# A change to a kernel

A Trainium2 kernel in raw Bass. Each change is traced through the code before it is run; then its result is given, and at the end why.

## The inputs

From the reference program:

~~~python
D_MODEL = 1024
BATCH = 1
SEQ = 512
DEPTH = 1
GRID_W = 64
N_MEM = 256
D_HYENA = 512
HYENA_GROUPS = 8
HYENA_ORDER = 2
SHORT_CONV = 3
FILTER_BANDS = 16
FILTER_EMB = 1 + 2 * FILTER_BANDS
FILTER_FF = 64
DECAY_TARGET = 1e-2
FAST_DECAY_PCT = 0.3
SLOW_DECAY_PCT = 1.5
N_Q_HEADS = 8
N_KV_HEADS = 2
HEAD_DIM = 64
D_ATTN = N_Q_HEADS * HEAD_DIM
D_KV = N_KV_HEADS * HEAD_DIM
Q_BLOCK = 128
ROPE_THETA = 10000.0
D_MIX = D_HYENA + D_ATTN
D_IN = (HYENA_ORDER + 1) * D_HYENA + D_ATTN + 2 * D_KV
MEM_HEADS = 4
MEM_HEAD_DIM = 128
D_MEM_ATTN = MEM_HEADS * MEM_HEAD_DIM
N_GROUPS = 4
EXPERTS_PER_GROUP = 4
N_EXPERTS = N_GROUPS * EXPERTS_PER_GROUP
TOP_K = 2
D_EXPERT = 512
EPS = 1e-6
kernel_name = 'hybrid_hyena_gqa_hmoe_encoder'
~~~

The reference program's inputs, by name, type and shape:

~~~text
x: float32 [1, 512, 1024]
mem: float32 [1, 256, 1024]
norm_mix: float32 [1, 1024]
w_in: float32 [1, 1024, 2304]
hyena_short_w: float32 [1, 3, 1536]
hyena_short_b: float32 [1, 1536]
filt_w1: float32 [1, 33, 64]
filt_b1: float32 [1, 64]
filt_w2: float32 [1, 64, 64]
filt_b2: float32 [1, 64]
filt_w3: float32 [1, 64, 2048]
filt_sin_freq: float32 [1, 2, 64]
hyena_skip: float32 [1, 2, 512]
attn_q_norm: float32 [1, 64]
attn_k_norm: float32 [1, 64]
out_norm_hyena: float32 [1, 512]
out_norm_attn: float32 [1, 512]
w_out: float32 [1, 1024, 1024]
norm_xattn: float32 [1, 1024]
norm_mem: float32 [1, 1024]
w_q_mem: float32 [1, 1024, 512]
w_k_mem: float32 [1, 1024, 512]
w_v_mem: float32 [1, 1024, 512]
mem_q_norm: float32 [1, 128]
mem_k_norm: float32 [1, 128]
w_o_mem: float32 [1, 512, 1024]
norm_moe: float32 [1, 1024]
w_router_grp: float32 [1, 1024, 4]
b_router_grp: float32 [1, 4]
w_router_exp: float32 [1, 1024, 16]
b_router_exp: float32 [1, 16]
w_gate: float32 [1, 16, 1024, 512]
w_up: float32 [1, 16, 1024, 512]
w_down: float32 [1, 16, 512, 1024]
~~~

## The kernel

This version passes the check below. Parts that the changes do not touch are left out, as marked.

~~~python
from contextlib import ExitStack
import numpy as np
import concourse.bass as bass
from concourse import mybir
F32 = mybir.dt.float32
F32R = mybir.dt.float32r
I32 = mybir.dt.int32
ALU = mybir.AluOpType
ACT = mybir.ActivationFunctionType
AX = mybir.AxisListType
P = 128
T, D = 512, 1024
# ... lines 13 to 15 left out
CH = 512
CT = CH // P
# ... lines 18 to 43 left out
NCOLS = _at
# ... lines 45 to 52 left out
def psum_jobs():
# ... lines 54 to 56 left out
    def spec(o, f):
        return [("spec", o, f, c) for c in range(4)]
    jobs += [("mk", j) for j in range(MT)] + [("hT", 0, k) for k in range(KT)] + filt(0, range(4))
    jobs += [("mv", j) for j in range(MT)]
    jobs += spec(0, 0) + filt(1, (0, 1)) + spec(0, 1) + filt(1, (2, 3))
    jobs += [("u", c) for c in range(4)] + [("l1", 0)] + spec(1, 0) + spec(1, 1)
    jobs += [("zT", 0, k) for k in range(4)] + [("u", c) for c in range(4, 8)] + [("l1", 1)]
    for o in range(2):
        jobs += ([("zT", o, k) for k in range(4)] if o else []) + [("fwd", o, f, c) for f in range(2) for c in range(4)]
        jobs += [("u", c) for c in range(8, 12)] if o == 0 else [(key, i) for key in ("q", "kv") for i in range(TT)]
# ... lines 67 to 71 left out
    for s in range(-2, n):
# ... lines 73 to 78 left out
        if s in HR_STEPS:
            jobs += [("hr", HR_STEPS.index(s))]
# ... lines 81 to 95 left out
def build(nc, a, out, xn_dram, y_dram):
    with ExitStack() as ctx:
        base = nc.sbuf_base + (-nc.sbuf_base) % 64
        used = []
        def at(name, kb, shape, dt=F32):
            return nc.alloc_sbuf_tensor_at(name, shape, dt, offset=base + int(kb * KB))
# ... lines 102 to 104 left out
        w_hi = [at(f"w_hi{s}", 12 + 4 * s, [P, 1024], F32R) for s in range(NSLOT)]
        sum_diff1 = at("sum_diff1", 24, [P, 2, 4, CH])
        qkv = at("qkv", 24, [P, TT, 768])
        rope_tmp = at("rope_tmp", 36, [P, 640])
        mk = at("mk", 40, [P, MT, 512])
        mv = at("mv", 44, [P, MT, 512])
        hT_hi = at("hT_hi", 48, [P, KT, T], F32R)
        hT_lo = at("hT_lo", 64, [P, KT, T], F32R)
        hT = at("hT", 48, [P, KT, T])
        memT_hi = at("memT_hi", 80, [P, KT, NM], F32R)
        memT_lo = at("memT_lo", 88, [P, KT, NM], F32R)
        w3 = [at("w3_sum", 96, [P, 2, CH]), at("w3_diff", 100, [P, 2, CH])]
        x_in = at("x_in", 120, [P, TT, D])
        mem_raw = at("mem_raw", 136, [P, MT, D])
        w1 = at("w1", 144, [FB, FF])
        w2 = at("w2", 144.5, [FF, FF])
        zemb = at("zemb", 146, [FB, T])
        a1 = at("a1", 148, [FF, T])
        a2 = at("a2", 150, [P, T])
        u = at("u", 80, [P, 12, T])
        dft = at("dft", 104, [P, 2, 4, HALF])
        idft = at("idft", 112, [P, 2, 4, HALF])
        spec = at("spec", 120, [P, 2, 2, 4, CH])
        decay = at("decay", 152, [P, 4, CH])
        zt = at("zt", 152, [P, 4, CH])
        q_sq = at("q_sq", 152, [P, TT, 512])
        ep = at("ep", 160, [P, 4, CH])
        mlp_arg = at("mlp_arg", 172, [FF, T])
        mlp_k = at("mlp_k", 174, [FF, T])
        l1sum = [at("l1sum0", 168, [P, CH]), at("l1sum1", 170, [P, CH])]
        fabs = [at("fabs0", 172, [P, 2, CH]), at("fabs1", 140, [P, 2, CH])]
        ab = at("ab", 168, [P, 4, CH])
# ... lines 137 to 143 stand in the diff
        kT = at("kT", 88, [P, NKV, 2, T], F32R)
        v_hi = at("v_hi", 192, [P, TT, NKV * HD], F32R)
        v_lo = at("v_lo", 194, [P, TT, NKV * HD], F32R)
        mkT = at("mkT", 168, [P, MH, NM])
        x2 = at("x2", 120, [P, TT, D])
        yT_hi = at("yT_hi", 136, [P, KT, T], F32R)
        yT_lo = at("yT_lo", 64, [P, KT, T], F32R)
        att = at("att", 152, [P, TT, 512])
        pr = at("pr", 48, [P, NPR, T])
        pT_hi = at("pT_hi", 56, [P, NPR, T], F32R)
        pT_lo = at("pT_lo", 72, [P, NPR, T], F32R)
        att_sq = at("att_sq", 172, [P, 512])
        inv_wide = at("inv_wide", 176, [P, TT, CT, 2, HD])
        o_sq = at("o_sq", 184, [P, TT, 512])
        y_sq = at("y_sq", 176, [P, CT, CH])
        xn = at("xn", 80, [P, TT, D])
        mq = at("mq", 152, [P, TT, 512])
        mqT = at("mqT", 160, [P, MH, T])
        mpT = at("mpT", 176, [P, MH, MT, T])
        moT_hi = at("moT_hi", 104, [P, MH, T], F32R)
        moT_lo = at("moT_lo", 112, [P, MH, T], F32R)
        slot = [at(f"slot{s}", 16 * s, [P, 4096]) for s in range(6)]
        e_hi = [at(f"e_hi{j}", 96 + 4 * j, [P, 1024], F32R) for j in range(NHI)]
        e_lo = [at(f"e_lo{s}", 16 * s, [P, 4096], F32R) for s in range(6)]
        hg = [at(f"hg{q}", 136 + 4 * q, [P, D]) for q in range(2)]
        hgT_hi = at("hgT_hi", 144, [P, KT * P], F32R)
        hgT_lo = at("hgT_lo", 148, [P, KT * P], F32R)
        sg = at("sg", 152, [P, FE])
        ga = at("ga", 154, [P, FE])
        gaT_hi = at("gaT_hi", 156, [P, FE], F32R)
        gaT_lo = at("gaT_lo", 158, [P, FE], F32R)
        eo = [at(f"eo{q}", 160 + 4 * q, [P, D]) for q in range(2)]
# ... lines 176 to 187 left out
        cols = at("cols", 196, [P, NCOLS])
# ... lines 189 to 194 left out
        small = at("small", 203, [P, 400])
        banks = [ctx.enter_context(nc.psum_tensor(f"bank{b}", [P, 512], F32)) for b in range(8)]
        def sem(name):
            return ctx.enter_context(nc.semaphore(name))
        jobs = psum_jobs()
        number, place, uses = {}, {}, [0] * 8
        turn, first_s = 0, jobs.index(("S", 0))
# ... lines 202 to 204 left out
                b = 6 + j[1] % 2
            else:
                number[j] = len(number)
                span = 6 if first_s <= n <= last_s else 8
                b, turn = turn % span, (turn + 1) % span
            place[j] = (b, uses[b])
            uses[b] += 1
        filled = sem("psum_filled")
        freed = [sem(f"bank{b}_freed") for b in range(8)]
        def bank(job):
            return banks[place[job][0]]
        def wait_filled(eng, job):
            eng.wait_ge(filled, number[job] + 1)
        def free(ins, job):
            ins.then_inc(freed[place[job][0]], 1)
        def wait_freed(eng, job):
            eng.wait_ge(freed[place[job][0]], place[job][1] + 1)
        def open_bank(pe, job):
            b, use = place[job]
            if use:
                pe.wait_ge(freed[b], use)
        ld = {k: sem(f"ld_{k}") for k in ("x", "mem", "cols", "rows", "rope", "ident", "mats", "iota", "w12", "w3", "zemb", "decay",
                                          "dft", "idft", "x2", "g_moe", "wr")}
        ld_back = [sem(f"rows_back{i}") for i in range(TT)]
        ring_ld = [sem(f"ring_ld{s}") for s in range(NSLOT)]
        s_wh = sem("weight_hi_ready")
        s_wl = sem("weight_lo_ready")
        ring_used = sem("ring_used")
        s_hi = sem("hi_ready")
        s_xn = sem("xn_ready")
        s_arg = sem("mlp_arg_ready")
        s_sin = sem("mlp_sin_done")
# ... lines 237 to 247 stand in the diff
        s_rms = sem("rms_ready")
        s_ms = sem("head_sums_ready")
        s_hrms = sem("head_rms_ready")
        s_abs = sem("filt_abs_ready")
        s_rope = sem("rope_ready")
        s_qhi = sem("q_hi_ready")
        s_qlo = sem("q_lo_ready")
        s_khi = sem("k_hi_ready")
        s_klo = sem("k_lo_ready")
        s_vhi = sem("v_hi_ready")
        s_vlo = sem("v_lo_ready")
        s_phi = sem("probs_hi_ready")
        s_hrec = sem("hyena_inverse_ready")
        s_hwide = sem("hyena_inverse_wide")
        s_qinv = sem("qk_norms_ready")
        s_mkn = sem("mk_normed")
        s_ysq = sem("y_square_ready")
        s_qsq = sem("q_square_ready")
        s_max = sem("score_max_ready")
        s_exp = sem("exp_done")
        s_att = sem("att_normed")
        s_yh = sem("y_hyena_ready")
        s_mqn = sem("mq_normed")
        s_mnorm = sem("mem_probs_ready")
        s_gq = sem("gq_scaled")
        s_asq = sem("probs_used")
        s_osq = sem("out_square_ready")
        s_store = sem("xn_stored")
        s_r1 = sem("route_group_logits")
        s_r2 = sem("route_group_exp")
        s_r3 = sem("route_expert_diff")
        s_r4 = sem("route_expert_exp")
# ... lines 280 to 305 left out
        def col(name, i=0, n=P):
            c = COLS[name] + i
            return cols[0:n, c:c + 1]
# ... lines 309 to 349 left out
        def _(sp_):
# ... lines 351 to 354 left out
            sp_.dma_start(cols[:], a["cols"]).then_inc(ld["cols"], 16)
# ... lines 356 to 403 left out
            nb = sp_.value_load(e_tab[0:1, 31:32], min_val=0, max_val=MAXB - NE) + NE
            def expert_load(b, q, c):
                e = sp_.value_load(e_tab[0:1, bass.ds(b, 1)], min_val=0, max_val=NE - 1)
                sp_.wait_ge(s_used, (count(b - 2, 3), count(b - 2, 7), count(b - 1, 11))[c])
                sp_.sem_inc(waited_sp, 1)
                s = 3 * q + c
                sp_.dma_start(slot_view(s), views[c][:, bass.ds(e, 1)].rearrange("p e t n -> p (e t) n"))\
                    .then_inc(w_ld[s], 16)
            for b, q, c in ((2, 0, 0), (2, 0, 1), (3, 1, 0), (3, 1, 1), (2, 0, 2)):
                expert_load(b, q, c)
            with sp_.Fori(4, nb, 2) as b:
                for q in range(2):
                    expert_load(b + q, q, 0)
                    expert_load(b + q, q, 1)
                    expert_load(b + q - 1, 1 - q, 2)
            expert_load(nb - 1, 1, 2)
            sp_.wait_ge(s_used, count(nb, 3))
            sp_.sem_inc(waited_sp, 1)
            for q in range(2):
                sp_.wait_ge(s_sc[q], nb * 8)
            for i in range(TT):
                for r in range(2):
                    sp_.dma_start(y_back[:, r, i, :], y_dram[r * T + i * P:r * T + (i + 1) * P, :])\
                        .then_inc(ld_back[i], 16)
            for i in range(TT):
                sp_.wait_ge(s_fin, 2 * (i + 1))
                sp_.dma_start(out[0, i * P:(i + 1) * P, :], x2[:, i, :]).then_inc(s_out, 16)
            sp_.wait_ge(s_out, 16 * TT)
        @block.gpsimd
        def _(pool):
            steps = [0]
            def link(ins):
# ... lines 436 to 468 stand in the diff
            for i in range(TT):
                pool.wait_ge(s_xn, TT + 3 + i + 1)
                pool.dma_start(xn_dram[i * P:(i + 1) * P, :], xn[:, i, :]).then_inc(s_store, 16)
            pool.wait_ge(s_rec, 1)
            pool.wait_ge(s_store, 16 * TT)
            pool.wait_ge(s_tab, 1)
            def meta(b, q):
                if not isinstance(b, int) or b >= 2:
                    pool.wait_ge(s_oa, b - 1)
                    pool.wait_ge(s_sc[q], (b - q) * 8)
                pool.tensor_copy(meta_i[:, q, 0:1], rec_sb[:, bass.ds(b, 1), 1:2].rearrange("p b c -> p (b c)"))
                pool.tensor_copy(meta_g[:, q, :], rec_sb[:, bass.ds(b, 1), 2:3].rearrange("p b c -> p (b c)"))\
                    .then_inc(s_meta, 1)
            def gather(b, q):
                if not isinstance(b, int) or b >= 2:
                    pool.wait_ge(s_t, 2 * b - 2)
                pool.tensor_copy(gather_i[:, q, :], rec_sb[:, bass.ds(b, 1), 0:1].rearrange("p b c -> p (b c)"))\
                    .then_inc(s_gi, 1)
                pool.wait_ge(s_gi, b + 1)
                pool.sem_inc(waited_pool, 1)
                pool.indirect_dma_start(hg[q][:], None, xn_dram,
                                        bass.IndirectOffsetOnAxis(ap=gather_i[:, q, :], axis=0)).then_inc(s_gath[q], 16)
            def scatter(b, q):
                pool.wait_ge(s_oa, b + 1)
                pool.wait_ge(s_meta, b + 1)
                if not isinstance(b, int) or b >= 1:
                    pool.wait_ge(s_sc[1 - q], (b + q) * 8)
                pool.sem_inc(waited_pool, 1)
                pool.indirect_dma_start(y_dram, bass.IndirectOffsetOnAxis(ap=meta_i[:, q, 0:1], axis=0),
                                        eo[q][:], None).then_inc(s_sc[q], 16)
            gather(0, 0)
# ... lines 500 to 508 left out
                gather(b + 2, 0)
                scatter(b - 1, 1)
                meta(b + 1, 1)
                gather(b + 3, 1)
                scatter(b, 0)
            scatter(nb - 1, 1)
            for q in range(2):
                pool.wait_ge(s_gath[q], (nb + 2) * 8)
        @block.scalar
        def _(act):
            steps = [0]
            def link(ins):
                steps[0] += 1
                ins.then_inc(achain, 1)
                act.wait_ge(achain, steps[0])
            def sine(j, dst):
                act.wait_ge(s_arg, j + 1)
                act.activation(dst[:], mlp_arg[:], ACT.Sin).then_inc(s_sin, 1)
            fb_flat = at("junk", 192, [P, D])[:]
            eps = small[:, 395:396]
            def rms(src, first, n, count):
                for i in range(n):
                    act.activation(fb_flat, src[:, i, :], ACT.Square, accum_out=small[:, first + i:first + i + 1])\
                        .then_inc(s_sq, 1)
                    act.wait_ge(s_sq, count - n + i + 1)
                act.activation(small[:, 16 + first:16 + first + n], small[:, first:first + n], ACT.Sqrt,
                               bias=eps, scale=1.0 / D).then_inc(s_rms, 1)
            act.wait_ge(ld["cols"], 16)
            link(act.activation(eps, col("token"), ACT.Copy, scale=0.0, bias=EPS))
            def abs_pair(o, t):
                wait_freed(act, ("filt", o, t, 0))
                wait_freed(act, ("filt", o, t, 1))
# ... lines 541 to 553 stand in the diff
                               scale=1.0 / width).then_inc(s_hrms, 1)
            def weight_hi(lo, n):
                for m in range(lo, lo + n):
                    act.wait_ge(ring_ld[m % NSLOT], 16 * (m // NSLOT + 1))
                    if m >= NSLOT:
                        wait_used(act, m - NSLOT)
                    act.activation(w_hi[m % NSLOT][:], w_raw[m % NSLOT][:], ACT.Copy).then_inc(s_wh, 1)
            def split_hi(job, dst, scale=1.0):
                wait_filled(act, job)
                act.activation(dst, bank(job)[:], ACT.Copy, scale=scale).then_inc(s_hi, 1)
            def centre_tap(lo):
                for c in range(lo, lo + 4):
                    job = ("u", c)
                    wait_filled(act, job)
                    act.activation(u[:, c, :].rearrange("p (two m) -> p two m", two=2),
                                   bank(job)[:].rearrange("p (m two) -> p two m", two=2), ACT.Identity,
                                   bias=col("short_b", c), scale=col("short_w", 12 + c)).then_inc(s_conv, 1)
            def evac(key, n, dst, scale=None):
                for j in range(n):
                    wait_filled(act, (key, j))
                    out_ = dst(j)
                    by = 1.0 if scale is None else small[:, scale + j:scale + j + 1]
                    free(act.activation(out_, bank((key, j))[:, 0:out_.shape[1]], ACT.Copy, scale=by), (key, j))
            def evac_z(o):
                for k in range(4):
                    job = ("zT", o, k)
                    wait_filled(act, job)
                    if o == 0 and k == 0:
                        wait_freed(act, ("filt", 1, 3, 1))
# ... lines 583 to 599 stand in the diff
                for c in range(2):
                    k = 2 * j + c
                    ins = act.activation(memT_hi[:, k, :], bank(job)[:, c * NM:(c + 1) * NM], ACT.Copy, scale=col("norm_mem", k))
                ins.then_inc(s_hi, 1)
            sine(0, a1)
            weight_hi(0, 3)
            act.wait_ge(ld["x"], 16 * TT)
            rms(x_in, 4, TT, TT)
            act.wait_ge(ld["mem"], 16)
            rms(mem_raw, 0, MT, TT + MT)
            act.wait_ge(s_arg, 2)
            act.activation(a2[0:FF, :], mlp_arg[:], ACT.Sin)
            act.activation(a2[FF:P, 1:T], mlp_arg[:, 1:T], ACT.Sin).then_inc(s_sin, 1)
            act.wait_ge(ld["w3"], 48)
            act.activation(w3[1][FF:P, :, :], w3[0][FF:P, :, :], ACT.Copy, scale=-1.0).then_inc(s_w3, 1)
            weight_hi(3, 1)
            for k in range(4):
                split_hi(("hT", 0, k), hT_hi[:, k, :], col("norm_mix", k))
            act.wait_ge(s_xn, TT + 1)
            evac("mk", MT, lambda j: mk[:, j, :], 16)
            for k in range(4, KT):
                split_hi(("hT", 0, k), hT_hi[:, k, :], col("norm_mix", k))
            weight_hi(4, 3)
            abs_pair(0, 0)
            abs_pair(0, 1)
            weight_hi(7, 1)
            abs_pair(0, 2)
# ... lines 627 to 643 stand in the diff
            act.wait_ge(ld["rows"], 16)
            act.activation(row("gq"), row("gq"), ACT.Copy, scale=HD ** -0.5).then_inc(s_gq, 1)
# ... lines 646 to 657 stand in the diff
                job = ("q", i)
                wait_filled(act, job)
                if i == 0:
                    wait_filled(act, ("fwd", 1, 1, 3))
                act.activation(q_sq[:, i, :], bank(job)[:], ACT.Square).then_inc(s_qsq, 1)
                free(act.activation(qkv[:, i, 0:512], bank(job)[:], ACT.Copy), job)
            weight_hi(26, 1)
            evac("kv", TT, lambda i: qkv[:, i, 512:768])
            weight_hi(27, 1)
            act.wait_ge(s_ab, 4)
            for i in range(TT):
                wait_freed(act, ("kv", i))
            act.activation(v_hi[:], qkv[:, :, 640:768], ACT.Copy).then_inc(s_vhi, 1)
            def q_split_hi(i, roped_count):
                act.wait_ge(s_rope, roped_count)
                act.activation(q_split[:, i, :, 0, :], qkv[:, i, 0:512].rearrange("p (h d) -> p h d", d=HD), ACT.Copy)\
                    .then_inc(s_qhi, 1)
            q_split_hi(0, 1)
            q_split_hi(1, 2)
            head_rms(230, TT * NKV, HD, 2)
            q_split_hi(2, 3)
            head_rms(240, TT * NQ, HD, 3)
            act.wait_ge(s_rope, 4)
            for w in (0, 2):
                ins = act.activation(k_split[:, :, :, w, :], qkv[:, :, 512:640].rearrange("p i (g d) -> p i g d", d=HD), ACT.Copy)
            ins.then_inc(s_khi, 1)
            q_split_hi(3, 5)
            weight_hi(28, 1)
            for j in range(2):
                wait_filled(act, ("mkT", j))
                free(act.activation(mkT[:, 2 * j:2 * j + 2, :].rearrange("p h m -> p (h m)"), bank(("mkT", j))[:], ACT.Copy),
                     ("mkT", j))
# ... lines 690 to 692 left out
            for h in range(NQ):
                wait_filled(act, ("qT", h))
                free(act.activation(qT[:, h, :], bank(("qT", h))[:], ACT.Copy), ("qT", h))
            for j in range(2 * NKV):
                wait_filled(act, ("kT", j))
                free(act.activation(kT[:, j // 2, j % 2, :], bank(("kT", j))[:], ACT.Copy), ("kT", j))
            job = ("hn",)
            wait_filled(act, job)
            free(act.activation(small[:, 280:312], bank(job)[:, 0:32], ACT.Sqrt, bias=eps, scale=1.0 / HD), job)
            def gqa_exp(s):
# ... lines 703 to 706 left out
                free(act.activation(pr[:, s % NPR, :], bank(("S", s))[:], ACT.Exp, bias=small[:, 100 + s:101 + s],
                                    scale=small[:, c0:c0 + 1],
                                    accum_out=small[:, 140 + s:141 + s]), ("S", s))
            def gqa_pt_hi(s):
# ... lines 711 to 713 left out
                act.activation(pT_hi[:, s % NPR, :], bank(("PT", s))[:], ACT.Copy).then_inc(s_phi, 1)
            def out_square(i):
# ... lines 716 to 718 left out
                free(act.activation(att[:, i, :], bank(job)[:], ACT.Copy), job)
# ... lines 720 to 749 left out
            for h in range(MH):
                wait_filled(act, ("mqT", h))
                free(act.activation(mqT[:, h, :], bank(("mqT", h))[:], ACT.Copy, scale=col("gmq")), ("mqT", h))
            head_rms(40, TT * MH, MHD, 5)
            act.wait_ge(s_mqn, 1)
            def mem_exp(s):
# ... lines 756 to 764 left out
                free(ins, ("MS", s))
            def mem_pt(s):
# ... lines 767 to 769 left out
                free(act.activation(mpT[:, 2 * hp:2 * hp + 2, :, i * P:(i + 1) * P],
                                    bank(job)[:].rearrange("p (h t n) -> p h t n", h=2, t=MT), ACT.Copy), job)
# ... lines 772 to 780 left out
            for k in range(0, KT, 2):
                wait_filled(act, ("hT", 2, k))
                free(act.activation(hT[:, k, :], bank(("hT", 2, k))[:], ACT.Copy, scale=col("norm_moe", k)), ("hT", 2, k))
# ... lines 784 to 788 left out
            def hi_part(b, slot_, part, j):
                if not isinstance(b, int) or count(b, j) > NHI:
                    act.wait_ge(s_used, count(b, j) - NHI)
                act.activation(e_hi[buffer(b, j)][:], slot[slot_][:, 1024 * part:1024 * (part + 1)], ACT.Copy).then_inc(s_ehi, 1)
# ... lines 793 to 798 left out
            def rows_hi(b):
                act.wait_ge(s_t, 2 * b + 2)
                for half in range(2):
                    ins = act.activation(hgT_hi[:, 512 * half:512 * (half + 1)], banks[half][:], ACT.Copy)
# ... lines 803 to 808 left out
            def actT_hi(b):
                act.wait_ge(s_at, b + 1)
                act.activation(gaT_hi[:], banks[4][:], ACT.Copy).then_inc(s_ahi, 1)
            def out_evac(b, q, used):
                act.wait_ge(s_used, used)
                act.wait_ge(s_meta, b + 1)
                act.activation(eo[q][:, 0:512], banks[5][:], ACT.Copy, scale=meta_g[:, q, :])
                act.activation(eo[q][:, 512:D], banks[6][:], ACT.Copy, scale=meta_g[:, q, :]).then_inc(s_oa, 1)
# ... lines 817 to 847 left out
        def _(dve):
            steps = [0]
            def link(ins):
                steps[0] += 1
                ins.then_inc(dchain, 1)
                dve.wait_ge(dchain, steps[0])
            def range_reduce(j):
# ... lines 855 to 861 left out
                link(dve.tensor_scalar(mlp_k[:], mlp_k[:], 12582912.0, None, ALU.subtract))
# ... lines 863 to 867 left out
            dve.wait_ge(ld["cols"], 16)
            def weight_lo(lo, n):
                for m in range(lo, lo + n):
                    dve.wait_ge(s_wh, m + 1)
                    slot_ = m % NSLOT
                    dve.tensor_tensor(w_lo[slot_][:], w_raw[slot_][:], w_hi[slot_][:].bitcast(F32), ALU.subtract)\
                        .then_inc(s_wl, 1)
            def split_lo(job, dst, hi, scale):
                dve.wait_ge(s_hi, splits.index(job) + 1)
                free(dve.scalar_tensor_tensor(dst, bank(job)[:], scale, hi.bitcast(F32), ALU.mult, ALU.subtract), job)
            range_reduce(0)
            dve.wait_ge(s_arg, 1)
            free(dve.tensor_copy(small[0:1, 399:400], cols[0:1, 0:1]), ("mlp", 0))
            for j in range(KT // 2):
                job = ("memT", j)
                dve.wait_ge(s_hi, splits.index(job) + 1)
                for c in range(2):
                    k = 2 * j + c
                    ins = dve.scalar_tensor_tensor(memT_lo[:, k, :], bank(job)[:, c * NM:(c + 1) * NM], col("norm_mem", k),
                                                   memT_hi[:, k, :].bitcast(F32), ALU.mult, ALU.subtract)
                free(ins, job)
# ... lines 889 to 892 left out
            for i in range(TT):
                dve.tensor_scalar(x_in[:, i, :], x_in[:, i, :], small[:, 20 + i:21 + i], None, ALU.mult).then_inc(s_xn, 1)
            dve.wait_ge(s_rms, 2)
            dve.reciprocal(small[:, 16:18], small[:, 16:18]).then_inc(s_xn, 1)
            dve.wait_ge(s_arg, 2)
            free(dve.tensor_copy(small[0:1, 399:400], cols[0:1, 0:1]), ("mlp", 1))
            weight_lo(3, 1)
            for k in range(KT):
                split_lo(("hT", 0, k), hT_lo[:, k, :], hT_hi[:, k, :], col("norm_mix", k))
            weight_lo(4, 3)
            dve.wait_ge(ld["decay"], 16)
            def filters(o, t):
                for part_ in range(2):
                    job = ("filt", o, t, part_)
                    wait_filled(dve, job)
                    free(dve.tensor_tensor(sum_diff[o][:, part_, t, :], bank(job)[:], decay[:, t, :], ALU.mult), job)
            def l1_add(o, t):
                dve.wait_ge(s_abs, 4 * o + t + 1)
                plus, minus = fabs[t % 2][:, 0, :], fabs[t % 2][:, 1, :]
                if t == 0:
                    dve.tensor_tensor(l1sum[o][:], plus, minus, ALU.max).then_inc(s_l1, 1)
                else:
                    link(dve.tensor_tensor(plus, plus, minus, ALU.max))
                    dve.tensor_tensor(l1sum[o][:], l1sum[o][:], plus, ALU.add).then_inc(s_l1, 1)
                dve.wait_ge(s_l1, 4 * o + t + 1)
            def l1_norm(o):
                job = ("l1", o)
                wait_filled(dve, job)
                at_ = slice(60 + CT * o, 60 + CT * (o + 1))
                free(dve.tensor_scalar(small[:, at_], bank(job)[:, 0:2 * CT:2], EPS, None, ALU.add), job)
                wait_freed(dve, job)
                c0 = COLS["skip"] + CT * o
# ... lines 925 to 930 stand in the diff
                    dve.wait_ge(s_conv, c + 1)
                    pe_, po = bank(job)[:, 0::2], bank(job)[:, 1::2]
                    ue, uo = u[:, c, 0:HALF], u[:, c, HALF:T]
                    w_prev, w_next = col("short_w", c), col("short_w", 24 + c)
                    dve.scalar_tensor_tensor(ue, po, w_next, ue, ALU.mult, ALU.add)
                    link(dve.scalar_tensor_tensor(uo, pe_, w_prev, uo, ALU.mult, ALU.add))
                    dve.scalar_tensor_tensor(ue[:, 1:HALF], po[:, 0:HALF - 1], w_prev, ue[:, 1:HALF], ALU.mult, ALU.add)
                    free(dve.scalar_tensor_tensor(uo[:, 0:HALF - 1], pe_[:, 1:HALF], w_next, uo[:, 0:HALF - 1],
                                                  ALU.mult, ALU.add), job)
            for t in range(4):
                filters(0, t)
            weight_lo(7, 1)
            l1_add(0, 0)
            l1_add(0, 1)
# ... lines 945 to 953 stand in the diff
            filters(1, 3)
            l1_add(1, 2)
            l1_add(1, 3)
            weight_lo(12, 2)
# ... lines 958 to 963 stand in the diff
                return dve.tensor_reduce(ss, sq3, AX.X, ALU.add)
            for j in range(MT):
                wait_freed(dve, ("mk", j))
                ins = head_sums(mk[:, j, :].rearrange("p (h d) -> p h d", d=MHD),
                                rope_tmp[:, 0:512].rearrange("p (h d) -> p h d", d=MHD), small[:, 40 + MH * j:44 + MH * j])
                if j < MT - 1:
                    link(ins)
            ins.then_inc(s_ms, 1)
            outer_taps(4)
# ... lines 973 to 1005 stand in the diff
                    wait_filled(dve, job)
                    n = CT * o + c
                    free(dve.scalar_tensor_tensor(u[:, c, :], u[:, c, :], small[:, 72 + n:73 + n], bank(job)[:],
                                                  ALU.mult, ALU.add), job)
                    wait_freed(dve, job)
                    dve.scalar_tensor_tensor(u[:, c, :], u[:, c, :], small[:, 60 + n:61 + n], u[:, CT * (o + 1) + c, :],
                                             ALU.mult, ALU.mult).then_inc(s_z, 1)
            def qk(i):
                return qkv[:, i, 0:640].rearrange("p (h d) -> p h d", d=HD)
            def roped(i, keys_done):
                x3 = qk(i)[:, 0:NQ, :]
                t3 = rope_tmp[:, 0:NQ * HD].rearrange("p (h d) -> p h d", d=HD)
                link(dve.tensor_tensor(x3, x3, row("gq").unsqueeze(1).to_broadcast([P, NQ, HD]), ALU.mult))
                x5 = qkv[:, i, 0:NQ * HD].rearrange("p (h s w d) -> p h s w d", s=2, w=2, d=HD // 4)
                t5 = rope_tmp[:, 0:NQ * HD].rearrange("p (h s w d) -> p h s w d", s=2, w=2, d=HD // 4)
                sn = rope[:, 1, i, :].rearrange("p (s w d) -> p s w d", s=2, w=2)
                for w in range(2):
                    for s in range(2):
                        ins = dve.tensor_tensor(t5[:, :, s, w, :], x5[:, :, s, 1 - w, :],
                                                sn[:, s, w, :].unsqueeze(1).to_broadcast([P, NQ, HD // 4]), ALU.mult)
                link(ins)
                link(dve.tensor_tensor(x3, x3, rope[:, 0, i, :].unsqueeze(1).to_broadcast([P, NQ, HD]), ALU.mult))
                dve.tensor_tensor(x3, x3, t3, ALU.add).then_inc(s_rope, 1)
                dve.wait_ge(s_rope, i + 1 + keys_done)
            pointwise(0, 0)
            weight_lo(19, 1)
            pointwise(0, 1)
            weight_lo(20, 2)
            outer_taps(8)
            gated(0)
            weight_lo(22, 1)
# ... lines 1037 to 1085 left out
            def q_split_lo(i):
                dve.wait_ge(s_qhi, i + 1)
                dve.tensor_tensor(q_split[:, i, :, 1, :], qkv[:, i, 0:512].rearrange("p (h d) -> p h d", d=HD),
                                  q_split[:, i, :, 0, :].bitcast(F32), ALU.subtract).then_inc(s_qlo, 1)
# ... lines 1090 to 1099 left out
            dve.tensor_tensor(k_split[:, :, :, 1, :], qkv[:, :, 512:640].rearrange("p i (g d) -> p i g d", d=HD),
                              k_split[:, :, :, 0, :].bitcast(F32), ALU.subtract).then_inc(s_klo, 1)
            q_split_lo(3)
            dve.wait_ge(s_vhi, 1)
            dve.tensor_tensor(v_lo[:], qkv[:, :, 640:768], v_hi[:].bitcast(F32), ALU.subtract).then_inc(s_vlo, 1)
# ... lines 1105 to 1111 left out
            def hyena_norm(c):
                job = ("hr", c)
                wait_filled(dve, job)
                free(dve.scalar_tensor_tensor(u[:, c, :], u[:, c, :], col("hyena_norm", c), bank(job)[:], ALU.mult, ALU.mult), job)
# ... lines 1116 to 1120 left out
                dve.tensor_tensor(pairs(yT_lo[:, c, :]), in_time, pairs(yT_hi[:, c, :].bitcast(F32)), ALU.subtract)\
# ... lines 1122 to 1128 left out
            def gqa_lo(s):
                job = ("PT", s)
                dve.wait_ge(s_phi, s + 1)
                free(dve.tensor_tensor(pT_lo[:, s % NPR, :], bank(job)[:], pT_hi[:, s % NPR, :].bitcast(F32), ALU.subtract), job)
# ... lines 1133 to 1139 left out
            for s in range(NSEQ):
# ... lines 1141 to 1147 left out
                if s - 2 in HR_STEPS:
                    hyena_norm(HR_STEPS.index(s - 2))
# ... lines 1150 to 1161 left out
            def residual(jobkey, h):
                for i in range(TT):
# ... lines 1164 to 1166 left out
                    free(dve.tensor_tensor(xs, xs, bank(job)[:], ALU.add), job)
# ... lines 1168 to 1218 left out
            for k in range(1, KT, 2):
                job = ("hT", 2, k)
                wait_filled(dve, job)
                free(dve.tensor_scalar(hT[:, k, :], bank(job)[:], col("norm_moe", k), None, ALU.mult), job)
# ... lines 1223 to 1241 left out
            free(ins, job)
# ... lines 1243 to 1245 left out
            dve.tensor_tensor(R3(84, 4), gl, bc(R(80, 4), 4), ALU.subtract).then_inc(s_r1, 1)
            first4 = row("first4").unsqueeze(1).to_broadcast([P, TT, 4])
            def first_only(dst, x, top, scratch, scratch1):
                link(dve.tensor_tensor(dst, x, bc(top, 4), ALU.is_equal))
                link(dve.tensor_tensor(scratch, dst, first4, ALU.mult))
                link(dve.tensor_reduce(scratch1, scratch, AX.X, ALU.max))
                link(dve.tensor_tensor(dst, scratch, bc(scratch1, 4), ALU.is_equal))
# ... lines 1253 to 1267 left out
            dve.tensor_tensor(R(200, 4), R(180, 4), R(176, 4), ALU.subtract).then_inc(s_r3, 1)
# ... lines 1269 to 1286 left out
            tok = cols[:, COLS["token"]:COLS["token"] + TT]
# ... lines 1288 to 1296 left out
            free(dve.tensor_copy(rt[:, 1500:1628], bank(job)[:, 0:128]), job)
# ... lines 1298 to 1307 left out
            def above(dst, x, bounds, op, scratch):
                link(dve.tensor_scalar(dst, x, float(bounds[0]), None, op))
                for v in bounds[1:]:
                    link(dve.scalar_tensor_tensor(dst, x, float(v), dst, op, ALU.add))
# ... lines 1312 to 1324 left out
            link(dve.tensor_tensor(R(1060, 16), inc, ov, ALU.subtract))
            link(dve.tensor_tensor(R(1060, 16), R(1060, 16), row("expert"), ALU.subtract))
# ... lines 1327 to 1339 left out
            link(dve.tensor_tensor(vals[:, :, 1], vals[:, :, 1], places, ALU.subtract))
# ... lines 1341 to 1363 left out
            free(dve.tensor_copy(rec_sb[:, 0:MAXB, 0:3], bank(job)[:, 0:3 * MAXB].rearrange("p (c b) -> p b c", c=3)), job)
            wait_freed(dve, job)
            dve.tensor_scalar(rec_sb[:, :, 1], rec_sb[:, :, 1], col("spare"), None, ALU.add).then_inc(s_rec, 1)
            def lo_part(b, slot_, part, j):
                dve.wait_ge(s_ehi, count(b, j))
                at_ = slice(1024 * part, 1024 * (part + 1))
                dve.tensor_tensor(e_lo[slot_][:, at_], slot[slot_][:, at_], e_hi[buffer(b, j)][:].bitcast(F32), ALU.subtract)\
# ... lines 1371 to 1375 left out
            def rows_lo(b):
                dve.wait_ge(s_rhi, b + 1)
                for half in range(2):
                    at_ = slice(512 * half, 512 * (half + 1))
                    ins = dve.tensor_tensor(hgT_lo[:, at_], banks[half][:], hgT_hi[:, at_].bitcast(F32), ALU.subtract)
# ... lines 1381 to 1387 left out
            def actT_lo(b):
                dve.wait_ge(s_ahi, b + 1)
                dve.tensor_tensor(gaT_lo[:], banks[4][:], gaT_hi[:].bitcast(F32), ALU.subtract).then_inc(s_alo, 1)
# ... lines 1391 to 1420 left out
        def _(pe):
            def done(ins):
                ins.then_inc(filled, 1)
            def accumulate(job, dst, pairs):
                for n, (l, r) in enumerate(pairs):
                    ins = pe.matmul(dst, l, r, start=(n == 0), stop=(n == len(pairs) - 1))
# ... lines 1427 to 1446 left out
            def residual_done(key):
                def ready(k):
                    if k % (KT // 2) == 0:
                        for i in range(TT):
                            wait_freed(pe, (key, 2 * k // KT, i))
# ... lines 1452 to 1492 left out
            def spec_jobs(o, f):
                for c in range(4):
                    job = ("spec", o, f, c)
# ... lines 1496 to 1538 left out
            def fwd_jobs(o):
                for f in range(2):
                    for c in range(4):
                        job = ("fwd", o, f, c)
# ... lines 1543 to 1549 left out
            def inv_jobs(o):
                pe.wait_ge(s_ab, 2 * o + 2)
# ... lines 1552 to 1621 left out
            for s in range(-2, NSEQ):
# ... lines 1623 to 1626 left out
                if s in HR_STEPS:
                    hyena_inverse_T(HR_STEPS.index(s))
# ... lines 1629 to 1706 left out
            def three(dst, act_hi, act_lo, w_hi_, w_lo_, first, last):
                pe.matmul(dst, act_hi, w_hi_, start=first, stop=False)
                pe.matmul(dst, act_hi, w_lo_, start=False, stop=False)
                return pe.matmul(dst, act_lo, w_hi_, start=False, stop=last)
# ... lines 1711 to 1758 left out
def _constants():
# ... lines 1760 to 1783 left out
    deltas = np.abs(np.linspace(np.log(1e-2) / 1.5, np.log(1e-2) / 0.3, CH, dtype=f32))
    decay = np.exp((-tl[:, None] * deltas[None, :]).astype(f32).astype(np.float64))[parity].reshape(4, P, CH).transpose(1, 0, 2)
# ... lines 1786 to 1805 left out
def kernel(**inputs):
# ... lines 1807 to 1819 left out
    arrays["cols"] = np.ascontiguousarray(np.concatenate(
# ... lines 1821 to 1841 left out
~~~

## The check

Each version is built for the chip and then run in the instruction-level simulator with its race detector on. The run must end, and the outputs must be finite and agree with the reference within bounds. A version can fail by a data race, a semaphore race, a deadlock, NaN or inf, wrong values, a read of memory that it has not written, or a refusal by the build. The simulator fills memory that was never written with NaN and refuses most reads of bytes that still belong to an earlier tile.

## Change 1, to the kernel above

~~~diff
--- before.py
+++ after.py
@@ -137,7 +137,6 @@
         sum_diff0 = at("sum_diff0", 176, [P, 2, 4, CH])
         sum_diff = [sum_diff0, sum_diff1]
         sd = at("sd", 176, [P, 2, 4, CH])
-        tmp = at("tmp", 192, [P, 2, CH])
         q_split = at("q_split", 136, [P, TT, NQ, 2, HD], F32R)
         k_split = at("k_split", 160, [P, TT, NKV, 3, HD], F32R)
         qT = at("qT", 104, [P, NQ, T], F32R)
@@ -237,11 +236,7 @@
         s_l1 = sem("l1_added")
         s_skip = sem("skip_scaled")
         s_w3 = sem("filter_weights_ready")
-        s_kab = sem("spec_ready")
         s_conv = sem("conv_ready")
-        s_a = sem("fwd_sum_ready")
-        s_b = sem("fwd_diff_ready")
-        s_pb = sem("prod_b_ready")
         s_ab = sem("prod_used")
         s_z = sem("z_ready")
         s_sq = sem("square_done")
@@ -436,33 +431,7 @@
                 steps[0] += 1
                 ins.then_inc(pchain, 1)
                 pool.wait_ge(pchain, steps[0])
-            def spec_parts(o, f):
-                for c in range(4):
-                    wait_freed(pool, ("spec", o, f, c))
-                for c in range(2):
-                    pool.tensor_tensor(spec[:, o, f, c, :], ep[:, c, :], ep[:, 2 + c, :], ALU.add)
-                    last = pool.tensor_tensor(spec[:, o, f, 2 + c, :], ep[:, c, :], ep[:, 2 + c, :], ALU.subtract)
-                last.then_inc(s_kab, 1)
             pool.memset(a2[FF:P, 0:1], 0.0).then_inc(s_w3, 1)
-            for o in range(2):
-                for f in range(2):
-                    spec_parts(o, f)
-            for o in range(2):
-                for f in range(2):
-                    n = 2 * o + f
-                    for c in range(4):
-                        wait_freed(pool, ("fwd", o, f, c))
-                    if n:
-                        pool.wait_ge(s_ab, n)
-                    pool.tensor_tensor(ab[:, 0, :], ep[:, 0, :], ep[:, 2, :], ALU.add)
-                    pool.tensor_tensor(ab[:, 1, :], ep[:, 1, :], ep[:, 3, :], ALU.add).then_inc(s_a, 1)
-                    pool.wait_ge(s_a, n + 1)
-                    pool.wait_ge(s_b, n + 1)
-                    kre, kim = spec[:, o, f, 2, :], spec[:, o, f, 3, :]
-                    pool.tensor_tensor(ep[:, 1, :], ab[:, 2, :], kre, ALU.mult)
-                    pool.tensor_tensor(ep[:, 3, :], ab[:, 3, :], kim, ALU.mult)
-                    pool.tensor_tensor(tmp[:, 0, :], ab[:, 2, :], kim, ALU.mult)
-                    pool.tensor_tensor(tmp[:, 1, :], ab[:, 3, :], kre, ALU.mult).then_inc(s_pb, 1)
             pool.wait_ge(s_hrec, 1)
             pool.tensor_copy(inv_wide[:].rearrange("p t c w d -> p (t c w) d"),
                              small[:, 280:312].unsqueeze(2).to_broadcast([P, 8 * TT, HD])).then_inc(s_hwide, 1)
@@ -541,13 +510,6 @@
                 if 4 * o + t >= 2:
                     act.wait_ge(s_l1, 4 * o + t - 1)
                 act.activation(fabs[t % 2][:], sum_diff[o][:, :, t, :], ACT.Abs).then_inc(s_abs, 1)
-            def evac_spec(o, f):
-                if 2 * o + f:
-                    act.wait_ge(s_kab, 2 * o + f)
-                for c in range(4):
-                    job = ("spec", o, f, c)
-                    wait_filled(act, job)
-                    free(act.activation(ep[:, c, :], bank(job)[:], ACT.Copy), job)
             def head_rms(first, n, width, count, floor=None):
                 act.wait_ge(s_ms, count)
                 act.activation(small[:, first:first + n], small[:, first:first + n], ACT.Sqrt, bias=eps if floor is None else floor,
@@ -583,17 +545,6 @@
                     if o == 1 and k == 0:
                         wait_filled(act, ("fwd", 0, 1, 3))
                     free(act.activation(zt[:, k, :], bank(job)[:], ACT.Copy), job)
-            def evac_fwd(o):
-                for f in range(2):
-                    for c in range(4):
-                        job = ("fwd", o, f, c)
-                        wait_filled(act, job)
-                        if c == 0:
-                            if o == 0 and f == 0:
-                                act.wait_ge(s_kab, 4)
-                            else:
-                                act.wait_ge(s_ab, 2 * o + f)
-                        free(act.activation(ep[:, c, :], bank(job)[:], ACT.Copy), job)
             for j in range(KT // 2):
                 job = ("memT", j)
                 wait_filled(act, job)
@@ -627,17 +578,13 @@
             abs_pair(0, 3)
             evac("mv", MT, lambda j: mv[:, j, :], 16)
             weight_hi(8, 3)
-            evac_spec(0, 0)
             abs_pair(1, 0)
             abs_pair(1, 1)
-            evac_spec(0, 1)
             abs_pair(1, 2)
             weight_hi(11, 1)
             abs_pair(1, 3)
             weight_hi(12, 2)
             centre_tap(0)
-            evac_spec(1, 0)
-            evac_spec(1, 1)
             weight_hi(14, 1)
             evac_z(0)
             weight_hi(15, 2)
@@ -646,12 +593,10 @@
             weight_hi(17, 1)
             centre_tap(4)
             weight_hi(18, 1)
-            evac_fwd(0)
             weight_hi(19, 3)
             centre_tap(8)
             weight_hi(22, 1)
             evac_z(1)
-            evac_fwd(1)
             head_rms(40, MT * MH, MHD, 1)
             weight_hi(23, 3)
             for i in range(TT):
@@ -925,6 +870,19 @@
                 dve.tensor_tensor(small[:, 72 + CT * o:72 + CT * (o + 1)], small[:, at_], cols[:, c0:c0 + CT], ALU.mult)\
                     .then_inc(s_skip, 1)
                 link(dve.reciprocal(small[:, at_], small[:, at_]))
+            def sums_and_differences(job, dst):
+                for c in range(2):
+                    wait_filled(dve, job(c))
+                    wait_filled(dve, job(2 + c))
+                    even, odd = bank(job(c))[:], bank(job(2 + c))[:]
+                    ins = dve.tensor_tensor(dst(c), even, odd, ALU.add)
+                    if c:
+                        free(ins, job(2))
+                    free(dve.tensor_tensor(dst(2 + c), even, odd, ALU.subtract), job(c))
+                wait_freed(dve, job(1))
+                free(dve.tensor_copy(small[0:1, 398:399], cols[0:1, 0:1]), job(3))
+            def spec_sums(o, f):
+                sums_and_differences(lambda c: ("spec", o, f, c), lambda c: spec[:, o, f, c, :])
             def outer_taps(lo):
                 for c in range(lo, lo + 4):
                     job = ("u", c)
@@ -945,9 +903,11 @@
             weight_lo(8, 3)
             l1_add(0, 2)
             l1_add(0, 3)
+            spec_sums(0, 0)
             filters(1, 0)
             filters(1, 1)
             l1_add(1, 0)
+            spec_sums(0, 1)
             filters(1, 2)
             l1_add(1, 1)
             weight_lo(11, 1)
@@ -958,6 +918,8 @@
             outer_taps(0)
             l1_norm(0)
             weight_lo(14, 1)
+            spec_sums(1, 0)
+            spec_sums(1, 1)
             weight_lo(15, 3)
             def head_sums(x3, sq3, ss):
                 link(dve.tensor_tensor(sq3, x3, x3, ALU.mult))
@@ -973,33 +935,28 @@
             l1_norm(1)
             weight_lo(18, 1)
             def pointwise(o, f):
-                n = 2 * o + f
-                for c in range(4):
-                    wait_freed(dve, ("fwd", o, f, c))
-                if n == 0:
-                    dve.wait_ge(s_kab, 4)
                 if o == 1 and f == 0:
                     wait_filled(dve, ("inv", 0, CT - 1))
-                dve.tensor_tensor(ab[:, 2, :], ep[:, 0, :], ep[:, 2, :], ALU.subtract)
-                dve.tensor_tensor(ab[:, 3, :], ep[:, 1, :], ep[:, 3, :], ALU.subtract).then_inc(s_b, 1)
-                dve.wait_ge(s_a, n + 1)
-                kre, kim = spec[:, o, f, 0, :], spec[:, o, f, 1, :]
-                are, aim = ab[:, 0, :], ab[:, 1, :]
+                sums_and_differences(lambda c: ("fwd", o, f, c), lambda c: ab[:, c, :])
                 s_ = sd[:, f]
-                dve.wait_ge(s_b, n + 1)
-                dve.tensor_tensor(s_[:, 0, :], are, kre, ALU.mult)
-                dve.tensor_tensor(s_[:, 1, :], aim, kim, ALU.mult)
-                dve.tensor_tensor(s_[:, 2, :], are, kim, ALU.mult)
-                link(dve.tensor_tensor(s_[:, 3, :], aim, kre, ALU.mult))
-                dve.tensor_tensor(ep[:, 0, :], s_[:, 0, :], s_[:, 1, :], ALU.subtract)
-                link(dve.tensor_tensor(ep[:, 2, :], s_[:, 2, :], s_[:, 3, :], ALU.add))
-                dve.wait_ge(s_pb, n + 1)
-                dve.tensor_tensor(ab[:, 0, :], ep[:, 1, :], ep[:, 3, :], ALU.subtract)
-                link(dve.tensor_tensor(ab[:, 1, :], tmp[:, 0, :], tmp[:, 1, :], ALU.add))
-                dve.tensor_tensor(s_[:, 0, :], ep[:, 0, :], ab[:, 0, :], ALU.add)
-                dve.tensor_tensor(s_[:, 2, :], ep[:, 0, :], ab[:, 0, :], ALU.subtract)
-                dve.tensor_tensor(s_[:, 1, :], ep[:, 2, :], ab[:, 1, :], ALU.add)
-                dve.tensor_tensor(s_[:, 3, :], ep[:, 2, :], ab[:, 1, :], ALU.subtract).then_inc(s_ab, 1)
+                k1re, k1im, k2re, k2im = (spec[:, o, f, n, :] for n in range(4))
+                are, aim, bre, bim = (ab[:, n, :] for n in range(4))
+                dve.tensor_tensor(s_[:, 0, :], are, k1re, ALU.mult)
+                dve.tensor_tensor(s_[:, 1, :], aim, k1im, ALU.mult)
+                dve.tensor_tensor(s_[:, 2, :], are, k1im, ALU.mult)
+                dve.tensor_tensor(s_[:, 3, :], aim, k1re, ALU.mult)
+                dve.tensor_tensor(ep[:, 0, :], bre, k2re, ALU.mult)
+                dve.tensor_tensor(ep[:, 1, :], bim, k2im, ALU.mult)
+                dve.tensor_tensor(ep[:, 2, :], bre, k2im, ALU.mult)
+                link(dve.tensor_tensor(ep[:, 3, :], bim, k2re, ALU.mult))
+                dve.tensor_tensor(ab[:, 0, :], s_[:, 0, :], s_[:, 1, :], ALU.subtract)
+                dve.tensor_tensor(ab[:, 1, :], s_[:, 2, :], s_[:, 3, :], ALU.add)
+                dve.tensor_tensor(ab[:, 2, :], ep[:, 0, :], ep[:, 1, :], ALU.subtract)
+                link(dve.tensor_tensor(ab[:, 3, :], ep[:, 2, :], ep[:, 3, :], ALU.add))
+                for n in range(2):
+                    dve.tensor_tensor(s_[:, n, :], ab[:, n, :], ab[:, 2 + n, :], ALU.add)
+                    ins = dve.tensor_tensor(s_[:, 2 + n, :], ab[:, n, :], ab[:, 2 + n, :], ALU.subtract)
+                ins.then_inc(s_ab, 1)
             def gated(o):
                 for c in range(CT):
                     job = ("inv", o, c)
~~~

### Trace

1. The hunks, in order:
- SBUF: `tmp` at 192 KB goes.
- Semaphores `s_kab`, `s_a`, `s_b` and `s_pb` go.
- Pool: `spec_parts` and the forward sums and B products go. The `a2` memset and `s_hrec` work stay.
- ACT: `evac_spec`, `evac_fwd` and their calls go.
- DVE: `sums_and_differences` and `spec_sums` arrive. They read PSUM jobs `("spec",o,f,c)` and write `spec`, with one-element copies to `small[0:1, 398:399]`.
- DVE: `spec_sums` calls land after `l1_add(0,3)`, after `l1_add(1,0)`, and twice after `weight_lo(14,1)`.
- DVE: `pointwise` now fills `ab` from the forward banks and does all products in `sd`, `ep` and `ab`.

2. Removed waits. `s_kab` ordered Pool's `spec` writes before DVE's reads and before ACT's reuse of `ep`. DVE now writes `spec` itself, and ACT no longer writes `ep` in this stretch. `s_a`, `s_b` and `s_pb` passed `ab`, `ep` and `tmp` between Pool and DVE, and all of that now sits on DVE. The printed users of the four semaphores all leave. `s_ab` still gets one increment per `pointwise`, four in all, as `pe.wait_ge(s_ab, 2 * o + 2)` needs.

3. Are bank releases counted correctly? For c=0, the add and subtract read jobs 0 and 2, and the subtract frees job 0. For c=1, the add frees job 2. It follows the c=0 subtract in DVE's strict FIFO, so the last read of job 2 precedes the release. The c=1 subtract frees job 1. `wait_freed(dve, job(1))` waits for it, then the copy frees job 3. Each job gets exactly one increment.

4. Does DVE read `ab` too early in `pointwise`? The last `ab` write is the c=1 subtract, whose completion is awaited through job 1. The eight products end in a `link`, and the four combinations end in another. The final adds into `s_` therefore read completed `ab`. RAW inside the block closes.

5. Does `spec` land on live bytes? It spans 120 to 152 KB, each (o,f) taking 8 KB. (0,0) and (0,1) cover `x_in`, whose hT transposes precede the spec jobs on PE. (1,0) covers 136 to 144, including `fabs1` at 140. `l1_add(1,3)` has finished through its `s_l1` wait. (1,1) covers `w1`, `w2`, `zemb`, `a1` and `a2`, whose MLP and filter matmuls precede the filled spec(1,1). `wait_filled` orders these.

6. Does `ab` at 168 to 176 land on live bytes? It covers `l1sum` and `fabs0`. Both `l1_norm` calls have waited for their PE jobs, and `l1_add` has consumed `fabs0`. `sd[:, 0]` at 176 replaces `sum_diff0`, whose PE readers precede forward(0,0). For o=1, `wait_filled(dve, ("inv", 0, CT - 1))` protects the old `sd`. These overlaps close.

7. Can the moved bank releases deadlock? PE takes spec(0,0), filt(1,0..1), spec(0,1), filt(1,2..3), u0..3, l1(0), spec(1,0), spec(1,1). DVE handles them in that order. A spec group needs four open banks out of eight, so c=0 waiting on jobs 0 and 2 is satisfiable.

8. The tight place is `weight_lo(19,1)` between `pointwise(0,0)` and `pointwise(0,1)`. It needs `weight_hi(19,...)`, hence release of ring entry 16 with three slots. If u(8) is the consumer of entry 16 (that line is left out), PE must pass eight forward jobs first. Those take eight banks, and u(8) reuses the bank of forward(0,0,0), already freed by `pointwise(0,0)`. u(9..11) take the other three. Then entry 19 is converted and `pointwise(0,1)` frees the rest. The printed order shows no cycle. The calls for o=1 fall in omitted lines.

9. Do the formulas match? Before, sums were `ep[c] + ep[2+c]` and differences `ep[c] - ep[2+c]`, with K sums at indices 0 and 1 and differences at 2 and 3. The new `dst(c)` and `dst(2 + c)` match. The A product is `are*k1re - aim*k1im` and `are*k1im + aim*k1re`; B likewise. Output indices n and 2+n match the old 0,2 and 1,3 pairs. The algebra is unchanged.

10. Are the operands legal? `even, odd = bank(job(c))[:], bank(job(2 + c))[:]` are two full PSUM tensors. They feed `dve.tensor_tensor(dst(c), even, odd, ALU.add)` and the subtract. The old code had ACT copy all four banks into SBUF `ep` first. The Trainium skill's page "PSUM — Partial Sum Buffer" says that a VectorE instruction may take at most one tensor input from PSUM, and that with two the second is read as zeros without an error. The exceptions there are pointer scalars and match-value pairs; `odd` is a [128, 512] tensor and is neither. Different banks give no exemption.

11. Consequence on the first trip, `spec_sums(0,0)`, c=0: `spec[:,0,0,0,:]` becomes even+0 and `spec[:,0,0,2,:]` becomes even-0. Sum and difference are equal and the odd half is lost. c=1 does the same for the imaginary part. The forward groups give `are == bre` and `aim == bim`. Both complex products become equal, so the final differences `s_[:, 2, :]` and `s_[:, 3, :]` are zero. These `sd` halves should carry real spectrum data. The inverse, the gate `u`, the Hyena output and the residual all take the error. The values stay finite, since only adds, multiplies and zeros are involved.

12. Other new accesses: the `small` copy reads loaded `cols` and writes column 398 of 400, in bounds. Outputs to SBUF are fp32, and no GpSimd instruction touches PSUM.

13. Weighing: banks, overlaps and algebra close on the printed lines. The two-PSUM-input `tensor_tensor` is met in all eight groups on every schedule. The skill's account points to silent zeros for the second operand, so finite wrong values are forecast. A refusal of the operand pair by the build is the next possibility.

Verdict before the run: it gives wrong values (chance of passing: 14 in 100).

### Result

The version was refused by the build.

~~~text
AssertionError: tensor_tensor: in0 and in1 cannot both be in PSUM; an instruction reads at most one non-scalar input from PSUM (copy one to SBUF first)
  line 792, in build: @block.vector
  line 906, in _: spec_sums(0, 0)
  line 885, in spec_sums: sums_and_differences(lambda c: ("spec", o, f, c), lambda c: spec[:, o, f, c, :])
  line 878, in sums_and_differences: ins = dve.tensor_tensor(dst(c), even, odd, ALU.add)
~~~

## Trying a fix

Step 10 already found this fault. The build rejects in0 and in1 both in PSUM at line 878, reached from `spec_sums(0, 0)` at line 906: `even` and `odd` are both bank views. One operand needs an SBUF copy; mending the helper also covers `pointwise`.

~~~diff
--- before.py
+++ after.py
@@ -875,11 +875,10 @@
                     wait_filled(dve, job(c))
                     wait_filled(dve, job(2 + c))
-                    even, odd = bank(job(c))[:], bank(job(2 + c))[:]
-                    ins = dve.tensor_tensor(dst(c), even, odd, ALU.add)
-                    if c:
-                        free(ins, job(2))
+                    even, odd = bank(job(c))[:], ep[:, c, :]
+                    free(dve.tensor_copy(odd, bank(job(2 + c))[:]), job(2 + c))
+                    wait_freed(dve, job(2 + c))
+                    dve.tensor_tensor(dst(c), even, odd, ALU.add)
                     free(dve.tensor_tensor(dst(2 + c), even, odd, ALU.subtract), job(c))
                 wait_freed(dve, job(1))
-                free(dve.tensor_copy(small[0:1, 398:399], cols[0:1, 0:1]), job(3))
             def spec_sums(o, f):
                 sums_and_differences(lambda c: ("spec", o, f, c), lambda c: spec[:, o, f, c, :])
~~~

Each add and subtract now reads one bank and one half of `ep`, whose space the removed evacuations used in the same stretch. `wait_freed` completes each copy before its use, and the wait on job 1 closes the group. All four jobs keep one release. Earlier `ep` readers are closed by a link or that wait. The main risk is an order in left-out lines that rested on the removed ACT or Pool waits; passing is likelier than not. Chance of passing: 85 in 100.

The patched version passed the check.

The pass confirms that one bank operand and one SBUF operand satisfy the build, and that reusing `ep` brought no race, deadlock or wrong value in the check; the patched version was not run on a chip. The patch cures the fault and keeps ACT and Pool out of the spectrum sums and products, at the price of two full-width DVE copies per group in place of the one-element copy. The forecast's "one half of `ep`" is wrong: `ep[:, c, :]` is a quarter.

## Why change 1 failed

The rule is the build's, and the Trainium skill's page "PSUM — Partial Sum Buffer" gives the same limit: a VectorE instruction may take at most one non-scalar input from PSUM. Before the change, ACT copied every bank to SBUF in `evac_spec` and `evac_fwd`, so the sums and differences on Pool and DVE read `ep` alone.

On a chip. The build refuses this version, so no program exists and nothing reaches a chip.

The trace in hindsight. Step 10 reached the right lines and the right rule. The error is in step 13, which says "so finite wrong values are forecast" and so ranks the refusal second, without asking whether the builder accepts the pair. The memory spaces of both operands are known when the call is made, and the check's own list includes a refusal by the build. A refusal comes before any value is computed, so it should have ranked first. The arithmetic of step 11 describes a program that was never built.

Step 2 passes over the removed `pool.wait_ge(s_ab, n)`, which held back the next write of `ab`. No step asks whether one `pointwise` may rewrite `ab` while the previous one's last adds read it. In the patched version `wait_freed(dve, job(2 + c))` stands between those adds and the next write of `ab`, so its pass does not show whether the failing version needed a wait there.

To carry over. When a change drops an evacuation and lets a VectorE instruction read matmul banks directly, count its non-scalar PSUM inputs; with two, forecast the build's refusal before any numerical result.
